# A change to a kernel

A Trainium2 kernel in Tile. Each change is traced through the code before it is run; then its result is given, and at the end why.

## The inputs

From the reference program:

~~~python
D_MODEL = 1024
BATCH = 1
SEQ = 2048
DEPTH = 1
D_DN = 512
DN_HEADS = 4
DN_HEAD_DIM = 128
CONV_WIDTH = 4
CHUNK = 64
D_ATT = 512
ATT_HEADS = 8
ATT_HEAD_DIM = 64
DILATED_PATTERNS = ((128, 1), (512, 4), (2048, 16))
N_BUCKETS = 32
MAX_DISTANCE = 2048
D_MIX = D_DN + D_ATT
D_IN = 4 * D_DN + 2 * DN_HEADS + 4 * D_ATT
EPS = 1e-6
kernel_name = "hybrid_deltanet_dilated_attention_layer"
_drawn_inputs = setup_inputs
def setup_inputs(seed: int = 0) -> dict:
    key = jax.random.key(seed)
    ks = jax.random.split(key, 11)
    x = jax.random.normal(ks[0], (BATCH, SEQ, D_MODEL), jnp.float32)
    norm_w = 1.0 + 0.1 * jax.random.normal(ks[1], (DEPTH, D_MODEL), jnp.float32)
    w_in = jax.random.normal(ks[2], (DEPTH, D_MODEL, D_IN), jnp.float32) * (D_MODEL ** -0.5)
    conv_w = jax.random.normal(ks[3], (DEPTH, CONV_WIDTH, 3 * D_DN), jnp.float32) * (CONV_WIDTH ** -0.5)
    a_log = jnp.log(jax.random.uniform(ks[4], (DEPTH, DN_HEADS), jnp.float32, minval=1.0, maxval=16.0))
    dt = jnp.exp(jax.random.uniform(ks[5], (DEPTH, DN_HEADS), jnp.float32,
                                    minval=math.log(1e-3), maxval=math.log(1e-1)))
    dt_bias = dt + jnp.log(-jnp.expm1(-dt))
    dn_norm_w = 1.0 + 0.1 * jax.random.normal(ks[6], (DEPTH, DN_HEAD_DIM), jnp.float32)
    q_norm_w = 1.0 + 0.1 * jax.random.normal(ks[7], (DEPTH, ATT_HEAD_DIM), jnp.float32)
    k_norm_w = 1.0 + 0.1 * jax.random.normal(ks[8], (DEPTH, ATT_HEAD_DIM), jnp.float32)
    rel_bias = 0.5 * jax.random.normal(ks[9], (ATT_HEADS, N_BUCKETS), jnp.float32)
    w_out = jax.random.normal(ks[10], (DEPTH, D_MIX, D_MODEL), jnp.float32) * (D_MIX ** -0.5)
    return {"x": x, "norm_w": norm_w, "w_in": w_in, "conv_w": conv_w, "a_log": a_log,
            "dt_bias": dt_bias, "dn_norm_w": dn_norm_w, "q_norm_w": q_norm_w,
            "k_norm_w": k_norm_w, "rel_bias": rel_bias, "w_out": w_out}
def setup_inputs(seed=0):
    import zlib
    import numpy as np
    out = dict(_drawn_inputs(seed))
    spreads = {}
    factors = {'q_norm_w': 8.0, 'k_norm_w': 8.0}
    for name, (base, spread) in spreads.items():
        noise = np.random.default_rng([zlib.crc32(name.encode()), seed]).standard_normal(out[name].shape)
        drawn = base * np.exp(spread * noise) if base else spread * noise
        out[name] = __import__('jax').numpy.asarray(drawn.astype(out[name].dtype))
    for name, factor in factors.items():
        out[name] = (out[name] * factor).astype(out[name].dtype)
    return out
~~~

## The kernel

This version passes the check below. Parts that the changes do not touch are left out, as marked.

~~~python
import math
from contextlib import ExitStack
import numpy as np
import concourse.bass as bass
import concourse.tile as tile
from concourse import mybir
F32 = mybir.dt.float32
F32R = mybir.dt.float32r
AF = mybir.ActivationFunctionType
ALU = mybir.AluOpType
AX = mybir.AxisListType
PSUM = bass.MemoryType.PSUM
DRAM = bass.MemoryType.DRAM
P = 128
S = 2048
D = 1024
KT = 8
NT = 16
EPS = 1e-6
NEG = -1.0e30
CH = 64
PR1A = (400000, 420000)
PE1A = 300000
PRINV = (440000, 760000)
PGATE = 1900000
PRPREP = 1200000
PROUT = 1000000
PJB = 2
SC1 = 3
QB, POB, FBB, PRB = 2, 2, 2, 3
CPE = ((0, 0, 0), (1, 1, 1))
EVE = (1, 1, 1)
PATT0 = 2400000
PSPLIT = 1950000
PATTERNS = ((128, 1), (512, 4), (2048, 16))
N_BUCKETS = 32
MAX_DISTANCE = 2048
# ... lines 38 to 48 left out
    id64 = (q == j)
    return np.concatenate([np.asarray(a, np.float32) for a in (ident, mneg, id64, tri, strict, even, odd)], 1)
def t5_bucket(dist):
    max_exact = N_BUCKETS // 2
    d = np.maximum(dist, 1).astype(np.float64)
    large = max_exact + (np.log(d / max_exact) / math.log(MAX_DISTANCE / max_exact)
                         * (N_BUCKETS - max_exact)).astype(np.int32)
    large = np.minimum(large, N_BUCKETS - 1)
    return np.where(dist < max_exact, dist, large).astype(np.int32)
def make_onehot():
    oh = np.zeros((N_BUCKETS + 1, 3, 256), np.float32)
    step = 191 - np.arange(256)
    ok = (step >= 0) & (step <= 128)
    for p, (_, r) in enumerate(PATTERNS):
        b = t5_bucket(np.clip(step, 0, 128) * r)
        oh[b[ok], p, np.nonzero(ok)[0]] = 1.0
        oh[N_BUCKETS, p, ~ok] = NEG
    return oh.reshape(N_BUCKETS + 1, 768)
def dap(t, off, dims):
    return bass.AP(tensor=t.tensor, offset=t.offset + off, ap=[list(d) for d in dims])
def hybrid(tc, xT, x, norm_w, w_in, conv_w, a_log, dt_bias, dn_norm_w, q_norm_w, k_norm_w,
# ... lines 70 to 72 left out
    def pool(name, bufs=1, side="left", space=None):
        g = tc.tile_pool(name=name, bufs=bufs, side=side, space=space) if space is not None else \
            tc.tile_pool(name=name, bufs=bufs, side=side)
        p = g.__enter__()
        opened.append(g)
        return p, g
    def close(g):
        opened.remove(g)
        g.__exit__(None, None, None)
    dma = nc.sync.dma_start
    dr, _ = pool("dr", space=DRAM)
    qkvT_d = [[dr.tile([P, 32, 2, CH], F32, name=f"cv{w}{p}") for p in range(2)] for w in range(3)]
    zs_d = dr.tile([S, 512], F32, name="zs_d")
    gate_d = [dr.tile([P, S], F32, name=f"gate{p}") for p in range(4)]
    rows_d = dr.tile([4, 4, S], F32, name="rows_d")
    rstd_d = dr.tile([1, S], F32, name="rstd_d")
    A_d = [dr.tile([2, 16, P, CH], F32, name=f"A{i}") for i in range(2)]
    Es_d = [dr.tile([2, 16, P, CH], F32, name=f"Es{i}") for i in range(2)]
    D0_d = [dr.tile([64, 32, 32], F32, name=f"D0{i}") for i in range(2)]
    qkT_d = [[dr.tile([P, S], F32, name=f"qk{w}{p}") for p in range(4)] for w in range(2)]
    v_d = dr.tile([S, 512], F32, name="v_d")
    y_d = dr.tile([S, 512], F32, name="y_d")
    bs_d = dr.tile([8, 3, 64 * 256], F32, name="bs_d")
    ml_d = [[dr.tile([2, 96, CH], F32, name=f"ml{h}{p}") for p in range(4)] for h in range(2)]
    F_d = [[dr.tile([3, 2, 1024], F32, name=f"F{h}{p}") for p in range(4)] for h in range(2)]
    mx_d = dr.tile([4, P, S], F32, name="mx_d")
    acc_d = dr.tile([S, D], F32, name="acc_d")
    cst, _ = pool("cst")
    cs = cst.tile([P, P + 2 * CH], F32, name="cs")
    ident, mneg, id64 = cs[:, :P], cs[:, P:P + CH], cs[:, P + CH:P + 2 * CH]
    nw = cst.tile([P, KT], F32, name="nw")
    cw = cst.tile([P, 12, 4], F32, name="cw")
    rstd = cst.tile([P, NT], F32, name="rstd")
    mhalf = cst.tile([P, 4], F32, name="mhalf")
    nc.vector.memset(mhalf, -0.5)
    phalf = cst.tile([P, 4], F32, name="phalf")
    nc.vector.memset(phalf, 0.5)
    ba = cst.tile([P, 8, NT], F32, name="ba")
    egl = [cst.tile([P, 64], F32, name=f"egl{i}") for i in range(2)]
    gc_u = cst.tile([P, 64], F32, name="gc_u")
    negc_u = cst.tile([P, 64], F32, name="negc_u")
    etl_u = cst.tile([P, 64], F32, name="etl_u")
    beta_u = cst.tile([P, 64], F32, name="beta_u")
    qw = cst.tile([P, 2], F32, name="qw")
    rs2 = cst.tile([P, NT], F32, name="rs2")
    ssqk = cst.tile([P, 64], F32, name="ssqk")
    sA_u = cst.tile([P, 64], F32, name="sA_u")
    ssqq = cst.tile([P, 64], F32, name="ssqq")
    ssqo = cst.tile([P, 64], F32, name="ssqo")
    xp0, xp0_g = pool("xp0", side="right")
    xp1, xp1_g = pool("xp1", side="left")
    xh, xl = {}, {}
    def alloc_x(tb, p_):
        xh[tb] = p_.tile([P, KT, 512], F32R, name=f"xh{tb % 2}")
        xl[tb] = p_.tile([P, KT, 512], F32R, name=f"xl{tb % 2}")
    for tb in range(4):
        alloc_x(tb, xp0 if tb < 2 else xp1)
    wp, wp_g = pool("wp", side="right")
    psA, psA_g = pool("psA", side="right", space=PSUM)
    def load_w(c0, n, eng, alt=None):
        ws = []
        for hf in range(2):
            raw = wp.tile([P, 4, 260], F32, name="wraw", bufs=2)
            dma(raw[:, :, :n], dap(w_in, hf * 512 * 4104 + c0, [[4104, P], [128 * 4104, 4], [1, n]]))
            if alt is not None and hf:
                wh = alt.tile([P, 4, 260], F32R, name="whz")
                wl = alt.tile([P, 4, 260], F32R, name="wlz")
            else:
                wh = wp.tile([P, 4, 260], F32R, name="wh", bufs=3)
                wl = wp.tile([P, 4, 260], F32R, name="wl", bufs=3)
            nc.scalar.activation(wh[:, :, :n], raw[:, :, :n], AF.Copy)
            eng.tensor_tensor(wl[:, :, :n], raw[:, :, :n], wh[:, :, :n].bitcast(F32), op=ALU.subtract)
            ws += [(wh, wl, k) for k in range(4)]
        return ws
    def proj_tok(ps, ws, tt, n):
        tb, o = divmod(tt, 4)
        for kt in range(KT):
            wh, wl, k = ws[kt]
            sh = xh[tb][:, kt, o * P:(o + 1) * P]
            sl = xl[tb][:, kt, o * P:(o + 1) * P]
            nc.tensor.matmul(ps[:, :n], sh, wh[:, k, :n], start=kt == 0, stop=False)
            nc.tensor.matmul(ps[:, :n], sh, wl[:, k, :n], start=False, stop=False)
            nc.tensor.matmul(ps[:, :n], sl, wh[:, k, :n], start=False, stop=kt == KT - 1)
    def proj_ch(ps, ws, c, tb):
        for kt in range(KT):
            wh, wl, k = ws[kt]
            nc.tensor.matmul(ps, wh[:, k, c * P:(c + 1) * P], xh[tb][:, kt, :], start=kt == 0, stop=False)
            nc.tensor.matmul(ps, wh[:, k, c * P:(c + 1) * P], xl[tb][:, kt, :], start=False, stop=False)
            nc.tensor.matmul(ps, wl[:, k, c * P:(c + 1) * P], xh[tb][:, kt, :], start=False, stop=kt == KT - 1)
    sp0, sp0_g = pool("sp0")
    dma(nw, norm_w)
    dnw_b = sp0.tile([P, P], F32, name="dnw_b")
    wz = [load_w(1536, 260, nc.vector), load_w(1796, 260, nc.vector, sp0)]
    nw_b = nw[:, :, None].to_broadcast([P, KT, P])
    def split_x(tt, p_, bufs):
        tb, o = divmod(tt, 4)
        xr = p_.tile([P, 1024], F32, name="big", bufs=bufs).rearrange("p (k c) -> p k c", k=KT)
        dma(xr, dap(xT, tt * P, [[S, P], [128 * S, KT], [1, P]]))
        nc.vector.tensor_tensor(xr, xr, nw_b, op=ALU.mult)
        hs = xh[tb][:, :, o * P:(o + 1) * P]
        nc.scalar.activation(hs, xr, AF.Copy)
        nc.vector.tensor_tensor(xl[tb][:, :, o * P:(o + 1) * P], xr, hs.bitcast(F32), op=ALU.subtract)
    for tt in range(NT):
        split_x(tt, sp0, 2)
        xn = sp0.tile([P, D], F32, name="xn", bufs=2)
        dma(xn, x[tt * P:(tt + 1) * P, :])
        ssq = sp0.tile([P, 1], F32, name="ssq", bufs=2)
        nc.scalar.activation(xn, xn, AF.Square, accum_out=ssq)
        nc.vector.tensor_scalar(ssq, ssq, 1.0 / D, EPS, op0=ALU.mult, op1=ALU.add)
        nc.gpsimd.tensor_tensor(rstd[:, tt:tt + 1], ssq, mhalf[:, :1], op=ALU.pow)
        zt = sp0.tile([P, 512], F32, name="zt", bufs=2)
        for b in range(2):
            ps = psA.tile([P, 512], F32, name="pj", bufs=PJB)
            proj_tok(ps, wz[b], tt, 260)
            n = 260 if b == 0 else 252
            if tt == 0 and b == 0:
                dma(dnw_b, dap(dn_norm_w, 0, [[0, P], [1, P]]))
                dma(cw, conv_w)
                dma(cs, consts[:, :P + 2 * CH])
                for w, src in enumerate((q_norm_w, k_norm_w)):
                    for s_ in range(2):
                        dma(qw[s_ * CH:(s_ + 1) * CH, w:w + 1], dap(src, 0, [[1, CH], [1, 1]]))
                nc.vector.tensor_scalar(qw[:, 0:1], qw[:, 0:1], 0.125, None, op0=ALU.mult)
            nc.scalar.activation(zt[:, b * 260:b * 260 + n], ps[:, :n], AF.Silu, scale=rstd[:, tt:tt + 1])
            if b:
                nc.vector.tensor_scalar(ba[:, :, tt], ps[:, 252:260], rstd[:, tt:tt + 1], None, op0=ALU.mult)
        nc.gpsimd.tensor_tensor(zt.rearrange("p (h d) -> p h d", h=4), zt.rearrange("p (h d) -> p h d", h=4),
                                dnw_b[:, None, :].to_broadcast([P, 4, P]), op=ALU.mult)
        dma(zs_d[tt * P:(tt + 1) * P, :], zt)
    rb = sp0.tile([N_BUCKETS + 1, 8], F32, name="rb")
    nc.vector.memset(rb, 1.0)
    dma(rb[:N_BUCKETS, :], rel_bias)
    oh = sp0.tile([N_BUCKETS + 1, 768], F32, name="oh")
    dma(oh, onehot)
    bv = sp0.tile([8, 3, 256], F32, name="bv")
    for i in range(2):
        pb = psA.tile([P, 512], F32, name="pm", bufs=1)
        n = 512 - 256 * i
        nc.tensor.matmul(pb[:8, :n], rb, oh[:, i * 512:i * 512 + n], start=True, stop=True)
        nc.vector.tensor_copy(bv.rearrange("p a b -> p (a b)")[:, i * 512:i * 512 + n], pb[:8, :n])
    for i in range(3):
        dma(dap(bs_d, i * 64 * 256, [[3 * 64 * 256, 8], [256, 64], [1, 256]]),
            bv[:, i, None, :].to_broadcast([8, 64, 256]))
    pr = psA.tile([P, 512], F32, name="pm", bufs=1)
    nc.tensor.transpose(pr[:NT, :P], rstd, ident)
    rr = sp0.tile([NT, P], F32, name="rr")
    nc.vector.tensor_copy(rr, pr[:NT, :P])
    dma(dap(rstd_d, 0, [[P, NT], [1, P]]), rr)
    close(sp0_g)
    spc, spc_g = pool("spc")
    rstd_b = spc.tile([P, S], F32, name="rstd_b")
    dma(rstd_b, dap(rstd_d, 0, [[0, P], [1, S]]))
    sp1, sp1_g = pool("sp1")
    msk = sp1.tile([P, 4, P], F32, name="msk")
    dma(msk.rearrange("p a b -> p (a b)"), consts[:, P + 2 * CH:])
    def small(name):
        return sp1.tile([P, 64], F32, name=name)
    bt = ba[:, 0:4, :].rearrange("p h t -> p (h t)")
    at = ba[:, 4:8, :]
    be = small("be")
    nc.scalar.activation(be, bt, AF.Exp, scale=-1.0)
    nc.vector.tensor_scalar(be, be, 1.0, None, op0=ALU.add)
    nc.vector.reciprocal(be, be)
    dtb = sp1.tile([P, 4], F32, name="dtb")
    dma(dtb, dap(dt_bias, 0, [[0, P], [1, 4]]))
    ea = sp1.tile([P, 4], F32, name="ea")
    dma(ea, dap(a_log, 0, [[0, P], [1, 4]]))
    nc.scalar.activation(ea, ea, AF.Exp)
    t_, mt, e_, d_, w_, w2, pl, g_ = (small(n) for n in ("t_", "mt", "e_", "d_", "w_", "w2", "pl", "g_"))
# ... lines 242 to 247 left out
    nc.vector.tensor_tensor(w_, e_, d_, op=ALU.mult)
    nc.vector.tensor_tensor(w2, w_, w_, op=ALU.mult)
# ... lines 250 to 252 left out
    nc.vector.scalar_tensor_tensor(pl, pl, 1.0, w_, op0=ALU.add, op1=ALU.mult)
# ... lines 254 to 257 left out
    pg = psA.tile([P, 512], F32, name="pm", bufs=1)
    for k in range(4):
        nc.tensor.matmul(pg[:, k * 64:(k + 1) * 64], msk[:, k], g_, start=True, stop=True)
    gct = sp1.tile([P, 2, 64], F32, name="gct")
# ... lines 262 to 264 left out
    pt_ = psA.tile([P, 512], F32, name="pm", bufs=1)
    for k, src in enumerate((gct[:, 0], gct[:, 1], be)):
        nc.tensor.transpose(pt_[:64, k * P:(k + 1) * P], src, ident)
    rw = sp1.tile([64, 4, P], F32, name="rw")
# ... lines 269 to 271 left out
    ul = sp1.tile([64, 3, P], F32, name="ul")
    for pair in range(2):
# ... lines 274 to 276 left out
    pu = psA.tile([P, 512], F32, name="pm", bufs=1)
# ... lines 278 to 287 left out
    def conv_proj(w, pair):
        ws = load_w(w * 512 + pair * 256, 256, nc.gpsimd)
        for c in range(2):
            ct = w * 4 + pair * 2 + c
            prev = None
            for tb in range(4):
                ps = psA.tile([P, 512], F32, name="pj", bufs=PJB)
                proj_ch(ps, ws, c, tb)
                u = spc.tile([P, 3 + 512], F32, name="cu", bufs=2)
# ... lines 297 to 302 left out
                y = spc.tile([P, 512], F32, name="cy", bufs=3)
# ... lines 304 to 309 left out
    def gate_proj(tbs, p_, rs):
        for g2 in range(2):
            ws = load_w(3592 + g2 * 256, 256, nc.gpsimd)
            for c in range(2):
                for i, tb in enumerate(tbs):
                    ps = psA.tile([P, 512], F32, name="pj", bufs=PJB)
                    proj_ch(ps, ws, c, tb)
                    y = p_.tile([P, 512], F32, name="cy", bufs=3)
                    nc.vector.tensor_tensor(y, ps, rs[:, i * 512:(i + 1) * 512], op=ALU.mult)
                    nc.scalar.activation(y, y, AF.Silu)
                    dma(gate_d[g2 * 2 + c][:, tb * 512:(tb + 1) * 512], y)
    for pair in range(2):
        conv_proj(1, pair)
    psD, psD_g = pool("psD", space=PSUM)
    def stage1a(pair, c0):
        hf, cc = divmod(c0, 16)
        u0 = pair * 32 + c0
        kT = mid.tile([P, 4, 2, CH], F32, name="kT1", bufs=1)
        dma(kT, qkvT_d[1][pair][:, c0:c0 + 4])
        gcr = mid.tile([P, 4 * CH], F32, name="t0", bufs=2)
        for s_ in range(2):
            dma(gcr[s_ * CH:(s_ + 1) * CH, :],
                dap(rows_d, (2 * pair + s_) * S + c0 * CH, [[0, CH], [1, 256]]))
        kk = psD.tile([P, 4, CH], F32, name="A", bufs=2)
# ... lines 334 to 339 left out
        a4 = mid.tile([P, 4 * CH], F32, name="t1", bufs=2).rearrange("p (u i) -> p u i", u=4)
        E = mid.tile([P, 4 * CH], F32, name="t2", bufs=3).rearrange("p (u i) -> p u i", u=4)
# ... lines 342 to 352 left out
        nc.vector.tensor_tensor(a4, kk, E, op=ALU.mult)
# ... lines 354 to 356 left out
    def inverse(hf):
        L = mid.tile([P, 1024], F32, name="big", bufs=3).rearrange("p (a b) -> p a b", a=32)
        Tt = mid.tile([P, 1024], F32, name="big", bufs=3).rearrange("p (a b) -> p a b", a=32)
        pr_ = mid.tile([P, 1024], F32, name="big", bufs=3).rearrange("p (a b) -> p a b", a=32)
# ... lines 361 to 369 left out
        D0 = pr_
# ... lines 371 to 374 left out
    for hf in range(2):
# ... lines 376 to 383 left out
        for pair in range(2):
            conv_proj(w, pair)
    gate_proj((2, 3), spc, rstd_b[:, 1024:])
    close(spc_g)
    close(xp1_g)
    dn, dn_g = pool("dn")
    sg, sg_g = pool("sg", side="right")
    rs0 = sg.tile([P, 1024], F32, name="rs0")
    dma(rs0, dap(rstd_d, 0, [[0, P], [1, 1024]]))
    tc.cur_priority = PGATE
    gate_proj((0, 1), sg, rs0)
    close(sg_g)
    def stage2(pair, c0):
        hf, cc = divmod(c0, 16)
        u0 = pair * 32 + c0
        m0 = pair * 32 + cc * 2
        g = {}
        kT = dn.tile([P, 4, 2, CH], F32, name="kT", bufs=3)
        qT = dn.tile([P, 4, 2, CH], F32, name="qT", bufs=2)
        vT = dn.tile([P, 4, 2, CH], F32, name="vT", bufs=1)
        dma(kT, qkvT_d[1][pair][:, c0:c0 + 4])
        dma(qT, qkvT_d[0][pair][:, c0:c0 + 4])
        dma(vT, qkvT_d[2][pair][:, c0:c0 + 4])
        Qd = dn.tile([P, 4, 2, CH], F32, name="Qd", bufs=3)
        for s_ in range(2):
            dma(Qd[:, :, s_], dap(rows_d, (12 + 2 * pair + s_) * S + c0 * CH, [[0, P], [CH, 4], [1, CH]]))
        nc.gpsimd.tensor_tensor(Qd, Qd, qT, op=ALU.mult)
        E = dn.tile([P, 4, CH], F32, name="E2", bufs=2)
        dma(E, Es_d[hf][pair, cc:cc + 4].rearrange("u p i -> p u i"))
        TT = dn.tile([P, 4, CH], F32, name="TT", bufs=3)
        D0 = dn.tile([P, 4, 32], F32, name="D0t", bufs=2)
        Xs = dn.tile([P, 4, 32], F32, name="Xs", bufs=1)
        dma(TT, A_d[hf][pair, cc:cc + 4].rearrange("u p i -> p u i"))
        for s_ in range(2):
            a = s_ * CH
            dma(D0[a:a + 32], dap(D0_d[hf], (m0 + s_) * 1024, [[32, 32], [2048, 4], [1, 32]]))
        px = psD.tile([P, 2, 4, 32], F32, name="A", bufs=2)
        for u in range(4):
            for s_ in range(2):
                a, b = s_ * CH, s_ * CH + 32
                nc.tensor.matmul(px[b:b + 32, 0, u], TT[a:a + 32, u, 32:64], D0[a:a + 32, u], start=True, stop=True)
        for s_ in range(2):
            b = s_ * CH + 32
            nc.vector.tensor_copy(Xs[b:b + 32], px[b:b + 32, 0])
        for u in range(4):
            for s_ in range(2):
                a, b = s_ * CH, s_ * CH + 32
                nc.tensor.matmul(px[a:a + 32, 1, u], Xs[b:b + 32, u], TT[b:b + 32, u, 32:64], start=True, stop=True)
        for s_ in range(2):
            a = s_ * CH
            nc.scalar.mul(TT[a:a + 32, :, 32:64], px[a:a + 32, 1], -1.0)
        pq = psD.tile([P, 2, 4, CH], F32, name="A", bufs=2)
        for u in range(4):
            for s_ in range(2):
                a = s_ * CH
                kc, qc = kT[:, u, s_], qT[:, u, s_]
                nc.tensor.matmul(pq[a:a + CH, 0, u], kc, qc, start=True, stop=True)
                nc.tensor.matmul(pq[a:a + CH, 1, u], qc, qc, start=True, stop=True)
        at_ = dn.tile([P, 4, CH], F32, name="at_", bufs=3)
        nc.vector.tensor_tensor(at_, pq[:, 0], E, op=ALU.mult)
        for u in range(4):
            nc.vector.tensor_tensor_reduce(out=E[:, u], in0=pq[:, 1, u], in1=id64, scale=1.0, scalar=0.0,
                                           op0=ALU.mult, op1=ALU.add, accum_out=ssqq[:, u0 + u:u0 + u + 1])
        sk = dn.tile([P, 2, 4], F32, name="sk", bufs=2)
        nc.vector.tensor_tensor(sk[:, 0], sA_u[:, u0:u0 + 4], etl_u[:, u0:u0 + 4], op=ALU.mult)
        nc.vector.tensor_scalar(sk[:, 1], ssqk[:, u0:u0 + 4], EPS, None, op0=ALU.add)
        nc.gpsimd.tensor_tensor(sk[:, 1], sk[:, 1], phalf[:, :4], op=ALU.pow)
        Ks = dn.tile([P, 4, P], F32, name="Ks", bufs=3)
        kV = dn.tile([P, 4, P], F32, name="kV", bufs=3)
        for w, (src, dst) in enumerate(((kT, Ks), (vT, kV))):
            tp = psD.tile([P, 4, P], F32, name="A", bufs=2)
            for u in range(4):
                nc.tensor.transpose(tp[:, u], src[:, u].rearrange("p s i -> p (s i)"), ident)
            if w == 0:
                nc.vector.tensor_tensor(dst, tp, sk[:, 0, :, None].to_broadcast([P, 4, P]), op=ALU.mult)
            else:
                for u in range(4):
                    nc.scalar.mul(dst[:, u], tp[:, u], sk[:, 1, u:u + 1])
        o4 = dn.tile([P, 4, P], F32, name="o4", bufs=2)
        return dict(kT=kT, Qd=Qd, TT=TT, at=at_, Ks=Ks, kV=kV, o4=o4)
    VNb = []
    for i in range(2):
        VNb.append([dn.tile([P, 2, P], F32, name=f"VN{i}{j}") for j in range(2)])
        for t in VNb[i]:
            nc.gpsimd.memset(t, 0.0)
    Sst = []
    for pair in range(2):
        s0 = dn.tile([P, 2, P], F32, name=f"S{pair}", bufs=2)
        nc.vector.memset(s0, 0.0)
        Sst.append(s0)
    def chain(pair, c, g):
        u = c % 4
        col = pair * 32 + c
        S0 = Sst[pair]
        pcs = psD.tile([P, 4, P], F32, name="C", bufs=2)
        pc, su = pcs[:, 0:2], pcs[:, 2:4]
        po = psD.tile([P, P], F32, name="O", bufs=1)
        for s_ in range(2):
            nc.tensor.matmul(pc[s_ * CH:(s_ + 1) * CH, 0], g["kT"][:, u, s_], S0[:, s_], start=True, stop=True)
        R = dn.tile([P, P], F32, name="R", bufs=2)
        nc.vector.scalar_tensor_tensor(R, pc[:, 0], negc_u[:, col:col + 1], g["kV"][:, u], op0=ALU.mult, op1=ALU.add)
        for s_ in range(2):
            a = slice(s_ * CH, (s_ + 1) * CH)
            nc.tensor.matmul(pc[a, 1], g["TT"][a, u], R[a], start=True, stop=True)
        VN = VNb[pair][c % 2]
        nc.vector.tensor_copy(VN[:CH, 0], pc[:CH, 1])
        nc.scalar.copy(VN[CH:, 1], pc[CH:, 1])
        nc.tensor.matmul(su, g["Ks"][:, u], VN, start=True, stop=True)
        S1 = dn.tile([P, 2, P], F32, name=f"S{pair}", bufs=2)
        for s_ in range(2):
            h = 2 * pair + s_
            nc.vector.scalar_tensor_tensor(S1[:, s_], S0[:, s_], egl[c % 2][:, h * NT + c // 2:h * NT + c // 2 + 1],
                                           su[:, s_], op0=ALU.mult, op1=ALU.add)
        Sst[pair] = S1
        for s_ in range(2):
            a = slice(s_ * CH, (s_ + 1) * CH)
            nc.tensor.matmul(po[a], g["Qd"][:, u, s_], S0[:, s_], start=True, stop=False)
            nc.tensor.matmul(po[a], g["at"][a, u], VN[a, s_], start=False, stop=True)
        jk = dn.tile([P, P], F32, name="jk", bufs=1)
        nc.scalar.copy(g["o4"][:, u], po)
        nc.scalar.activation(jk, po, AF.Square, accum_out=ssqo[:, col:col + 1])
    def dn_out(pair, c0, g):
        u0 = pair * 32 + c0
        zs = dn.tile([P, 4, P], F32, name="zs", bufs=1)
        for s_ in range(2):
            h = 2 * pair + s_
            dma(zs[s_ * CH:(s_ + 1) * CH], dap(zs_d, c0 * CH * 512 + h * P, [[512, CH], [CH * 512, 4], [1, P]]))
        f = dn.tile([P, 2, 4], F32, name="f", bufs=2)
        nc.vector.tensor_scalar(f[:, 0], ssqq[:, u0:u0 + 4], EPS, EPS * P, op0=ALU.add, op1=ALU.mult)
        nc.vector.scalar_tensor_tensor(f[:, 1], ssqo[:, u0:u0 + 4], 1.0 / P, f[:, 0], op0=ALU.mult, op1=ALU.add)
        nc.gpsimd.tensor_tensor(f[:, 1], f[:, 1], mhalf[:, :4], op=ALU.pow)
# ... lines 515 to 517 left out
        for s_ in range(2):
# ... lines 519 to 521 left out
    prio = {"chain": 1000000, "prep": PRPREP, "out": PROUT}
    def at_prio(k, f, *args):
        tc.cur_priority = prio[k]
        r = f(*args)
        prio[k] = tc.cur_priority
        return r
    G = {}
    for p_ in range(2):
        G[p_] = at_prio("prep", stage2, p_, 0)
    for c0 in range(0, 32, 4):
        cur = dict(G)
        for u in range(4):
            for p_ in range(2):
                at_prio("chain", chain, p_, c0 + u, cur[p_])
            if u == 0:
                for p_ in range(2):
                    if c0 + 4 < 32:
                        G[p_] = at_prio("prep", stage2, p_, c0 + 4)
        for p_ in range(2):
            at_prio("out", dn_out, p_, c0, cur[p_])
    close(psD_g)
    close(dn_g)
    late = []
    def att_post(w, g2, tt, ps):
        qn = mid.tile([P, 4 * CH], F32, name="t2", bufs=3)
        nc.scalar.copy(qn, ps)
        qn = qn.rearrange("p (h d) -> p h d", h=4)
        sq = mid.tile([P, 4 * CH], F32, name="t0", bufs=2).rearrange("p (h d) -> p h d", h=4)
        nc.gpsimd.tensor_tensor(sq, qn, qn, op=ALU.mult)
        ss = mid.tile([P, 4], F32, name="ss", bufs=4)
# ... lines 552 to 556 left out
        def rest():
            pt = psA.tile([P, 2, P], F32, name="pm", bufs=1)
            for j in range(2):
                nc.tensor.transpose(pt[:, j, :], qn[:, 2 * j:2 * j + 2, :].rearrange("p h d -> p (h d)"), ident)
            qs = mid.tile([P, 2, P], F32, name="qs", bufs=2)
            nc.scalar.mul(qs, pt, qw[:, w:w + 1])
            for j in range(2):
                dma(qkT_d[w][2 * g2 + j][:, tt * P:(tt + 1) * P], qs[:, j, :])
        late.append(rest)
    def att_proj(hf):
        for g2 in range(2):
            for w in (1, 0, 2):
                ws = load_w(2056 + w * 512 + g2 * 256, 256, nc.gpsimd)
                for tt in range(hf * 8, hf * 8 + 8):
                    ps = psA.tile([P, 512], F32, name="pj", bufs=PJB)
                    proj_tok(ps, ws, tt, 256)
                    ps = ps[:, :256]
                    if w == 2:
                        vs = mid.tile([P, 4 * CH], F32, name="t1", bufs=2)
# ... lines 576 to 587 left out
    for tb in (2, 3):
# ... lines 589 to 595 left out
    def att_half(at, kbuf, psT, psX, hf, p):
# ... lines 597 to 599 left out
        q1 = at.tile([P, 1024], F32, name="q1", bufs=QB)
# ... lines 601 to 603 left out
        bias = at.tile([P, 3, 192], F32, name="bias", bufs=2)
        for s_ in range(2):
# ... lines 606 to 608 left out
        ml = at.tile([P, 3, 2, 16], F32, name="ml", bufs=2)
        ops = []
        def psum(name, ring, nbuf):
            i = turn[name] = turn.get(name, -1) + 1
            ps = ring[i % len(ring)] if hf else psT
            return ps.tile([P, 384], F32, name=name, bufs=nbuf if ps is psT else 1)
        def block(pat, unit, subs, tr, cps, plan, V, pv, c0):
# ... lines 616 to 625 left out
            pr = at.tile([P, 384], F32, name="pr", bufs=PRB)
# ... lines 627 to 647 left out
        L, H, A_ = slice(0, 64), slice(64, P), slice(0, P)
        for pat, r in enumerate(R3):
            q, k = (t_.rearrange("p (i c) -> p c i", c=r) for t_ in (q1, k1))
            op = at.tile([P, 1024], F32, name=f"op{pat}", bufs=2)
            ops.append(op)
            V = None
            for tg in range(8):
                pv = PV
                if pat < 2:
# ... lines 657 to 661 left out
                    if r == 1 and tl % 4 == 0:
                        v0 = max(t - 1, 0)
                        n = t + 4 - v0
                        V = at.tile([P, 8, P], F32, name="V", bufs=2)
                        dma(V[:, :n], dap(v_d, v0 * P * 512 + p * P, [[512, P], [P * 512, n], [1, P]]))
                        vo = -v0
                    elif r == 4 and tl == 0:
                        V = at.tile([P, 8, P], F32, name="V", bufs=2)
# ... lines 670 to 684 left out
                else:
                    c = 2 * tg
                    if tg % 4 == 0:
                        V = at.tile([P, 8, P], F32, name="V", bufs=2)
# ... lines 689 to 712 left out
        mr = at.tile([96, P], F32, name="mr")
# ... lines 714 to 716 left out
        mm = at.tile([32, 3, 2, CH], F32, name="mm")
# ... lines 718 to 722 left out
        def nat(i, pat):
            return mm[:, pat, i].rearrange("p (c j) -> p j c", c=R3[pat])
        def shp(ap, pat):
            return ap.rearrange("p (j c) -> p j c", c=R3[pat])
        M = at.tile([32, CH], F32, name="M")
        e = at.tile([32, 3, CH], F32, name="e")
        lt = at.tile([32, CH], F32, name="lt")
        lp = at.tile([32, CH], F32, name="lp")
# ... lines 731 to 743 left out
        for qd in range(2):
            Fb = at.tile([P, 3, 512], F32, name="Fb", bufs=FBB)
            for s_ in range(2):
                dma(Fb[s_ * CH:(s_ + 1) * CH], dap(Fd, s_ * 1024 + qd * 512, [[0, CH], [2 * 1024, 3], [1, 512]]))
            gt = at.tile([P, 512], F32, name="gt", bufs=2)
# ... lines 749 to 758 left out
    at, at_g = pool("at")
    psT, psT_g = pool("psT", space=PSUM)
    K0 = at.tile([P, S], F32, name="K0")
    PV = psT.tile([P, 512], F32, name="pv", bufs=1)
    PT = [at.tile([P, 4, P], F32, name=f"pT{i}") for i in range(3)]
# ... lines 764 to 773 left out
    psX, psX_g = pool("psX", side="right", space=PSUM)
    tc.cur_priority = 3500000
    wo, wo_g = pool("wo", side="right")
    K1 = wo.tile([P, S], F32, name="K1")
    W = []
    for kt in range(KT):
        raw = wo.tile([P, D], F32, name="res", bufs=2)
        dma(raw, w_out[kt * P:(kt + 1) * P, :])
        wh = wo.tile([P, D], F32R, name=f"woh{kt}")
        wl = wo.tile([P, D], F32R, name=f"wol{kt}")
        nc.scalar.activation(wh, raw, AF.Copy)
        nc.vector.tensor_tensor(wl, raw, wh.bitcast(F32), op=ALU.subtract)
        W.append((wh, wl))
    def out_split(src, n, name="mh", bufs=3):
        mh = wo.tile([P, n, P], F32R, name=name, bufs=bufs)
        mlo = wo.tile([P, n, P], F32R, name=name + "l", bufs=bufs)
        nc.scalar.copy(mh, src)
        nc.vector.tensor_tensor(mlo, src, mh.bitcast(F32), op=ALU.subtract)
        return mh, mlo
    def out_mm(ps, bufs, tt, ops, res_src, dst):
        sl = slice(tt * P, (tt + 1) * P)
        res = wo.tile([P, D], F32, name="res", bufs=2)
        dma(res, res_src[sl, :])
        for b in range(2):
            cs_ = slice(b * 512, (b + 1) * 512)
            po = ps.tile([P, 512], F32, name="po", bufs=bufs)
            for i, (h, l, (wh, wl)) in enumerate(ops):
                nc.tensor.matmul(po, h, wh[:, cs_], start=i == 0, stop=False)
                nc.tensor.matmul(po, h, wl[:, cs_], start=False, stop=False)
                nc.tensor.matmul(po, l, wh[:, cs_], start=False, stop=i == len(ops) - 1)
            nc.vector.tensor_tensor(res[:, cs_], po, res[:, cs_], op=ALU.add)
        dma(dst[sl, :], res)
    def dn_ops(ps, name, bufs, tt):
        yt = wo.tile([P, 512], F32, name="yt", bufs=3)
        dma(yt, y_d[tt * P:(tt + 1) * P, :])
        yT = ps.tile([P, 512], F32, name=name, bufs=bufs).rearrange("p (k c) -> p k c", k=4)
        for k in range(4):
            nc.tensor.transpose(yT[:, k], yt[:, k * P:(k + 1) * P], ident)
        h, l = out_split(yT, 4)
        return [(h[:, k], l[:, k], W[k]) for k in range(4)]
    def att_ops(tt, n):
        mt = wo.tile([P, 512], F32, name="yt", bufs=3).rearrange("p (k c) -> p k c", k=4)
        dma(mt[:, :n], mx_d[:n, :, tt * P:(tt + 1) * P].rearrange("k p c -> p k c"))
        h, l = out_split(mt[:, :n], 4) if n == 4 else out_split(mt[:, :n], n, "mq", 3)
        return [(h[:, i], l[:, i], W[4 + i]) for i in range(n)]
    def last_ops(t0):
        mt = wo.tile([P, 512], F32, name="yt", bufs=3).rearrange("p (k c) -> p k c", k=4)
        dma(mt.rearrange("p a b -> p (a b)"), mx_d[3, :, t0 * P:(t0 + 4) * P])
        h, l = out_split(mt, 4, "mw", 2)
        return [[(h[:, i], l[:, i], W[7])] for i in range(4)]
    Q1, Q2 = range(8, 11), range(11, 16)
    tc.cur_priority = 4000000
    for tt in list(range(8)) + list(Q2):
        out_mm(psX, POB, tt, dn_ops(psX, "po", POB, tt), x, acc_d)
    tc.cur_priority = 5000000
    for p in range(4):
        att_half(at, [K0, K1], psT, psX, 1, p)
    tc.cur_priority = 6000000
    for tt in range(8):
        out_mm(psX, POB, tt, att_ops(tt, 4), acc_d, out)
    for tt in Q2:
        out_mm(psX, POB, tt, att_ops(tt, 3), acc_d, acc_d)
    close(psX_g)
    close(psT_g)
    psO, psO_g = pool("psO2", space=PSUM)
    q1 = [dn_ops(psO, "yT", 1, tt) + att_ops(tt, 3) for tt in Q1]
    last = last_ops(8) + last_ops(12)
    for tt, o in zip(Q1, q1):
        out_mm(psO, 7, tt, o + last[tt - 8], x, out)
    for tt in Q2:
        out_mm(psO, 7, tt, last[tt - 8], acc_d, out)
    for g in reversed(list(opened)):
        close(g)
def kernel(x, norm_w, w_in, conv_w, a_log, dt_bias, dn_norm_w, q_norm_w, k_norm_w, rel_bias, w_out):
    import concourse.bacc as _bacc
    from concourse.bass_utils import run_bass_kernel_spmd as _run
    f = np.ascontiguousarray
    arrays = dict(
        xT=f(np.asarray(x)[0].T), x=f(np.asarray(x)[0]),
        norm_w=f(np.asarray(norm_w)[0].reshape(KT, P).T), w_in=f(np.asarray(w_in)[0]),
        conv_w=f(np.asarray(conv_w)[0].reshape(4, 12, P).transpose(2, 1, 0)),
        a_log=f(a_log), dt_bias=f(dt_bias), dn_norm_w=f(dn_norm_w), q_norm_w=f(q_norm_w), k_norm_w=f(k_norm_w),
        rel_bias=f(np.asarray(rel_bias).T), w_out=f(np.asarray(w_out)[0]),
        consts=make_consts(), onehot=make_onehot())
    nc = _bacc.Bacc("TRN2", target_bir_lowering=False, num_devices=1)
    args = {k: nc.dram_tensor("in_" + k, a.shape, mybir.dt.from_np(a.dtype), kind="ExternalInput").ap()
            for k, a in arrays.items()}
    out = nc.dram_tensor("out_0_dram", (S, D), F32, kind="ExternalOutput").ap()
    with tile.TileContext(nc, schedule_with_timeline_sim=True) as tc:
        hybrid(tc, **args, out=out)
    r = _run(nc, [{"in_" + k: a for k, a in arrays.items()}], core_ids=[0])
    return np.asarray(r.results[0]["out_0_dram"]).reshape(1, S, D)
~~~

## The check

Each version is built for the chip and then run in the instruction-level simulator with its race detector on. The run must end, and the outputs must be finite and agree with the reference within bounds. A version can fail by a data race, a semaphore race, a deadlock, NaN or inf, wrong values, a read of memory that it has not written, or a refusal by the build. The simulator fills memory that was never written with NaN and refuses most reads of bytes that still belong to an earlier tile. Tile gives a tile its slot at its first write; tiles of one tag take their slots in the order in which the code first writes them, while other ready work may be reordered; a deadlock over slots is found when the kernel is built. The race detector takes semaphore waits and drains, with what follows from them, as order. Queue order serves between TensorE's matmuls and transposes, except in the row-tile case below; on another engine it does not order a compute instruction's write after an earlier compute instruction's read, whatever the distance. It also counts as data races, when nothing orders them, two engines on one PSUM bank and 32-partition quadrant, reads included; two matmuls from different row tiles of one tiling mode into one bank and quadrant; and two Pool instructions in which different Q7 cores both read or both write the same 16 partitions, the cores being counted from each operand's start partition. A wait on an engine's compute instruction covers its earlier compute instructions. Most reads of SBUF or PSUM bytes last written under another tensor's name are refused, padding included.

## Change 1, to the kernel above

~~~diff
--- before.py
+++ after.py
@@ -25,13 +25,15 @@
 PGATE = 1900000
 PRPREP = 1200000
 PROUT = 1000000
+VNE = 0
+SUM = 0
 PJB = 2
 SC1 = 3
 QB, POB, FBB, PRB = 2, 2, 2, 3
 CPE = ((0, 0, 0), (1, 1, 1))
 EVE = (1, 1, 1)
 PATT0 = 2400000
-PSPLIT = 1950000
+PSPLIT = 2500000
 PATTERNS = ((128, 1), (512, 4), (2048, 16))
 N_BUCKETS = 32
 MAX_DISTANCE = 2048
@@ -132,7 +134,7 @@
     def load_w(c0, n, eng, alt=None):
         ws = []
         for hf in range(2):
-            raw = wp.tile([P, 4, 260], F32, name="wraw", bufs=2)
+            raw = (wp if alt is None else alt).tile([P, 4, 260], F32, name="wraw", bufs=2)
             dma(raw[:, :, :n], dap(w_in, hf * 512 * 4104 + c0, [[4104, P], [128 * 4104, 4], [1, n]]))
             if alt is not None and hf:
                 wh = alt.tile([P, 4, 260], F32R, name="whz")
@@ -144,15 +146,14 @@
             eng.tensor_tensor(wl[:, :, :n], raw[:, :, :n], wh[:, :, :n].bitcast(F32), op=ALU.subtract)
             ws += [(wh, wl, k) for k in range(4)]
         return ws
-    def proj_tok(ps, ws, tt, n):
+    def proj_tok(ps, ws, tt, n, by_part=False):
         tb, o = divmod(tt, 4)
-        for kt in range(KT):
-            wh, wl, k = ws[kt]
-            sh = xh[tb][:, kt, o * P:(o + 1) * P]
-            sl = xl[tb][:, kt, o * P:(o + 1) * P]
-            nc.tensor.matmul(ps[:, :n], sh, wh[:, k, :n], start=kt == 0, stop=False)
-            nc.tensor.matmul(ps[:, :n], sh, wl[:, k, :n], start=False, stop=False)
-            nc.tensor.matmul(ps[:, :n], sl, wh[:, k, :n], start=False, stop=kt == KT - 1)
+        jobs = [(kt, x_, w_) for kt in range(KT) for x_, w_ in ((xh, 0), (xh, 1), (xl, 0))]
+        if by_part:
+            jobs = [jobs[3 * kt + i] for i in (0, 2, 1) for kt in range(KT)]
+        for j, (kt, x_, w_) in enumerate(jobs):
+            w = ws[kt][w_][:, ws[kt][2], :n]
+            nc.tensor.matmul(ps[:, :n], x_[tb][:, kt, o * P:(o + 1) * P], w, start=j == 0, stop=j == len(jobs) - 1)
     def proj_ch(ps, ws, c, tb):
         for kt in range(KT):
             wh, wl, k = ws[kt]
@@ -162,18 +163,24 @@
     sp0, sp0_g = pool("sp0")
     dma(nw, norm_w)
     dnw_b = sp0.tile([P, P], F32, name="dnw_b")
-    wz = [load_w(1536, 260, nc.vector), load_w(1796, 260, nc.vector, sp0)]
-    nw_b = nw[:, :, None].to_broadcast([P, KT, P])
-    def split_x(tt, p_, bufs):
+    def split_x(tt, p_, bufs, parts=1):
         tb, o = divmod(tt, 4)
         xr = p_.tile([P, 1024], F32, name="big", bufs=bufs).rearrange("p (k c) -> p k c", k=KT)
-        dma(xr, dap(xT, tt * P, [[S, P], [128 * S, KT], [1, P]]))
-        nc.vector.tensor_tensor(xr, xr, nw_b, op=ALU.mult)
-        hs = xh[tb][:, :, o * P:(o + 1) * P]
-        nc.scalar.activation(hs, xr, AF.Copy)
-        nc.vector.tensor_tensor(xl[tb][:, :, o * P:(o + 1) * P], xr, hs.bitcast(F32), op=ALU.subtract)
+        hs, ls = (t[tb][:, :, o * P:(o + 1) * P] for t in (xh, xl))
+        n = KT // parts
+        for i in range(parts):
+            k = slice(i * n, (i + 1) * n)
+            dma(xr[:, k], dap(xT, tt * P + i * n * 128 * S, [[S, P], [128 * S, n], [1, P]]))
+        for i in range(parts):
+            k = slice(i * n, (i + 1) * n)
+            nc.vector.tensor_tensor(xr[:, k], xr[:, k], nw[:, k, None].to_broadcast([P, n, P]), op=ALU.mult)
+            nc.scalar.activation(hs[:, k], xr[:, k], AF.Copy)
+            nc.vector.tensor_tensor(ls[:, k], xr[:, k], hs[:, k].bitcast(F32), op=ALU.subtract)
+    split_x(0, sp0, 2, 2)
+    wz = [load_w(1536, 260, nc.vector), load_w(1796, 260, nc.gpsimd, sp0)]
     for tt in range(NT):
-        split_x(tt, sp0, 2)
+        if tt:
+            split_x(tt, sp0, 2)
         xn = sp0.tile([P, D], F32, name="xn", bufs=2)
         dma(xn, x[tt * P:(tt + 1) * P, :])
         ssq = sp0.tile([P, 1], F32, name="ssq", bufs=2)
@@ -183,10 +190,11 @@
         zt = sp0.tile([P, 512], F32, name="zt", bufs=2)
         for b in range(2):
             ps = psA.tile([P, 512], F32, name="pj", bufs=PJB)
-            proj_tok(ps, wz[b], tt, 260)
+            proj_tok(ps, wz[b], tt, 260, tt == 0)
             n = 260 if b == 0 else 252
             if tt == 0 and b == 0:
                 dma(dnw_b, dap(dn_norm_w, 0, [[0, P], [1, P]]))
+            if tt == 3 and b == 0:
                 dma(cw, conv_w)
                 dma(cs, consts[:, :P + 2 * CH])
                 for w, src in enumerate((q_norm_w, k_norm_w)):
@@ -199,20 +207,6 @@
         nc.gpsimd.tensor_tensor(zt.rearrange("p (h d) -> p h d", h=4), zt.rearrange("p (h d) -> p h d", h=4),
                                 dnw_b[:, None, :].to_broadcast([P, 4, P]), op=ALU.mult)
         dma(zs_d[tt * P:(tt + 1) * P, :], zt)
-    rb = sp0.tile([N_BUCKETS + 1, 8], F32, name="rb")
-    nc.vector.memset(rb, 1.0)
-    dma(rb[:N_BUCKETS, :], rel_bias)
-    oh = sp0.tile([N_BUCKETS + 1, 768], F32, name="oh")
-    dma(oh, onehot)
-    bv = sp0.tile([8, 3, 256], F32, name="bv")
-    for i in range(2):
-        pb = psA.tile([P, 512], F32, name="pm", bufs=1)
-        n = 512 - 256 * i
-        nc.tensor.matmul(pb[:8, :n], rb, oh[:, i * 512:i * 512 + n], start=True, stop=True)
-        nc.vector.tensor_copy(bv.rearrange("p a b -> p (a b)")[:, i * 512:i * 512 + n], pb[:8, :n])
-    for i in range(3):
-        dma(dap(bs_d, i * 64 * 256, [[3 * 64 * 256, 8], [256, 64], [1, 256]]),
-            bv[:, i, None, :].to_broadcast([8, 64, 256]))
     pr = psA.tile([P, 512], F32, name="pm", bufs=1)
     nc.tensor.transpose(pr[:NT, :P], rstd, ident)
     rr = sp0.tile([NT, P], F32, name="rr")
@@ -392,12 +386,26 @@
     dma(rs0, dap(rstd_d, 0, [[0, P], [1, 1024]]))
     tc.cur_priority = PGATE
     gate_proj((0, 1), sg, rs0)
+    rb = sg.tile([N_BUCKETS + 1, 8], F32, name="rb")
+    nc.vector.memset(rb, 1.0)
+    dma(rb[:N_BUCKETS, :], rel_bias)
+    oh = sg.tile([N_BUCKETS + 1, 768], F32, name="oh")
+    dma(oh, onehot)
+    bv = sg.tile([8, 3, 256], F32, name="bv")
+    for i in range(2):
+        pb = psA.tile([P, 512], F32, name="pm", bufs=1)
+        n = 512 - 256 * i
+        nc.tensor.matmul(pb[:8, :n], rb, oh[:, i * 512:i * 512 + n], start=True, stop=True)
+        nc.vector.tensor_copy(bv.rearrange("p a b -> p (a b)")[:, i * 512:i * 512 + n], pb[:8, :n])
+    for i in range(3):
+        dma(dap(bs_d, i * 64 * 256, [[3 * 64 * 256, 8], [256, 64], [1, 256]]),
+            bv[:, i, None, :].to_broadcast([8, 64, 256]))
     close(sg_g)
     def stage2(pair, c0):
         hf, cc = divmod(c0, 16)
         u0 = pair * 32 + c0
         m0 = pair * 32 + cc * 2
-        g = {}
+        g0 = c0 // 2 + pair
         kT = dn.tile([P, 4, 2, CH], F32, name="kT", bufs=3)
         qT = dn.tile([P, 4, 2, CH], F32, name="qT", bufs=2)
         vT = dn.tile([P, 4, 2, CH], F32, name="vT", bufs=1)
@@ -408,42 +416,46 @@
         for s_ in range(2):
             dma(Qd[:, :, s_], dap(rows_d, (12 + 2 * pair + s_) * S + c0 * CH, [[0, P], [CH, 4], [1, CH]]))
         nc.gpsimd.tensor_tensor(Qd, Qd, qT, op=ALU.mult)
+        q2 = dn.tile([P, 4, 2, CH], F32, name="q2", bufs=1)
+        nc.gpsimd.tensor_tensor(q2, qT, qT, op=ALU.mult)
         E = dn.tile([P, 4, CH], F32, name="E2", bufs=2)
         dma(E, Es_d[hf][pair, cc:cc + 4].rearrange("u p i -> p u i"))
-        TT = dn.tile([P, 4, CH], F32, name="TT", bufs=3)
+        TT = TTb[g0 % 3]
         D0 = dn.tile([P, 4, 32], F32, name="D0t", bufs=2)
         Xs = dn.tile([P, 4, 32], F32, name="Xs", bufs=1)
-        dma(TT, A_d[hf][pair, cc:cc + 4].rearrange("u p i -> p u i"))
         for s_ in range(2):
             a = s_ * CH
+            dma(TT[a:a + CH, :, a:a + CH], A_d[hf][pair, cc:cc + 4, a:a + CH].rearrange("u p i -> p u i"))
             dma(D0[a:a + 32], dap(D0_d[hf], (m0 + s_) * 1024, [[32, 32], [2048, 4], [1, 32]]))
         px = psD.tile([P, 2, 4, 32], F32, name="A", bufs=2)
         for u in range(4):
             for s_ in range(2):
                 a, b = s_ * CH, s_ * CH + 32
-                nc.tensor.matmul(px[b:b + 32, 0, u], TT[a:a + 32, u, 32:64], D0[a:a + 32, u], start=True, stop=True)
+                nc.tensor.matmul(px[b:b + 32, 0, u], TT[a:a + 32, u, b:b + 32], D0[a:a + 32, u], start=True, stop=True)
         for s_ in range(2):
             b = s_ * CH + 32
             nc.vector.tensor_copy(Xs[b:b + 32], px[b:b + 32, 0])
         for u in range(4):
             for s_ in range(2):
                 a, b = s_ * CH, s_ * CH + 32
-                nc.tensor.matmul(px[a:a + 32, 1, u], Xs[b:b + 32, u], TT[b:b + 32, u, 32:64], start=True, stop=True)
-        for s_ in range(2):
-            a = s_ * CH
-            nc.scalar.mul(TT[a:a + 32, :, 32:64], px[a:a + 32, 1], -1.0)
+                nc.tensor.matmul(px[a:a + 32, 1, u], Xs[b:b + 32, u], TT[b:b + 32, u, b:b + 32], start=True, stop=True)
+        for s_ in range(2):
+            a, b = s_ * CH, s_ * CH + 32
+            nc.scalar.mul(TT[a:a + 32, :, b:b + 32], px[a:a + 32, 1], -1.0)
         pq = psD.tile([P, 2, 4, CH], F32, name="A", bufs=2)
         for u in range(4):
             for s_ in range(2):
                 a = s_ * CH
-                kc, qc = kT[:, u, s_], qT[:, u, s_]
-                nc.tensor.matmul(pq[a:a + CH, 0, u], kc, qc, start=True, stop=True)
-                nc.tensor.matmul(pq[a:a + CH, 1, u], qc, qc, start=True, stop=True)
-        at_ = dn.tile([P, 4, CH], F32, name="at_", bufs=3)
-        nc.vector.tensor_tensor(at_, pq[:, 0], E, op=ALU.mult)
+                nc.tensor.matmul(pq[a:a + CH, 0, u], kT[:, u, s_], qT[:, u, s_], start=True, stop=True)
         for u in range(4):
-            nc.vector.tensor_tensor_reduce(out=E[:, u], in0=pq[:, 1, u], in1=id64, scale=1.0, scalar=0.0,
-                                           op0=ALU.mult, op1=ALU.add, accum_out=ssqq[:, u0 + u:u0 + u + 1])
+            for s_ in range(2):
+                a = s_ * CH
+                nc.tensor.matmul(pq[a:a + CH, 1, 0, u:u + 1], q2[:, u, s_], ones1, start=True, stop=True)
+        at_ = ATb[g0 % 3]
+        for s_ in range(2):
+            a = slice(s_ * CH, (s_ + 1) * CH)
+            nc.vector.tensor_tensor(at_[a, :, a], pq[a, 0], E[a], op=ALU.mult)
+        nc.vector.tensor_copy(ssqq[:, u0:u0 + 4], pq[:, 1, 0, 0:4])
         sk = dn.tile([P, 2, 4], F32, name="sk", bufs=2)
         nc.vector.tensor_tensor(sk[:, 0], sA_u[:, u0:u0 + 4], etl_u[:, u0:u0 + 4], op=ALU.mult)
         nc.vector.tensor_scalar(sk[:, 1], ssqk[:, u0:u0 + 4], EPS, None, op0=ALU.add)
@@ -461,11 +473,14 @@
                     nc.scalar.mul(dst[:, u], tp[:, u], sk[:, 1, u:u + 1])
         o4 = dn.tile([P, 4, P], F32, name="o4", bufs=2)
         return dict(kT=kT, Qd=Qd, TT=TT, at=at_, Ks=Ks, kV=kV, o4=o4)
-    VNb = []
-    for i in range(2):
-        VNb.append([dn.tile([P, 2, P], F32, name=f"VN{i}{j}") for j in range(2)])
-        for t in VNb[i]:
+    ones1 = dn.tile([P, 1], F32, name="ones1")
+    nc.gpsimd.memset(ones1, 1.0)
+    TTb, ATb = [], []
+    for i in range(3):
+        for lst, nm in ((TTb, "TT"), (ATb, "at")):
+            t = dn.tile([P, 4, P], F32, name=f"{nm}{i}")
             nc.gpsimd.memset(t, 0.0)
+            lst.append(t)
     Sst = []
     for pair in range(2):
         s0 = dn.tile([P, 2, P], F32, name=f"S{pair}", bufs=2)
@@ -476,29 +491,34 @@
         col = pair * 32 + c
         S0 = Sst[pair]
         pcs = psD.tile([P, 4, P], F32, name="C", bufs=2)
-        pc, su = pcs[:, 0:2], pcs[:, 2:4]
-        po = psD.tile([P, P], F32, name="O", bufs=1)
+        pos = psD.tile([P, 2, P], F32, name="O", bufs=1)
+        if SUM:
+            pc, su, po = pcs[:, 0:2], (pcs[:, 2], pos[:, 0]), pcs[:, 3]
+        else:
+            pc, su, po = pcs[:, 0:2], (pcs[:, 2], pos[:, 1]), pos[:, 0]
         for s_ in range(2):
             nc.tensor.matmul(pc[s_ * CH:(s_ + 1) * CH, 0], g["kT"][:, u, s_], S0[:, s_], start=True, stop=True)
         R = dn.tile([P, P], F32, name="R", bufs=2)
         nc.vector.scalar_tensor_tensor(R, pc[:, 0], negc_u[:, col:col + 1], g["kV"][:, u], op0=ALU.mult, op1=ALU.add)
+        nc.tensor.matmul(pc[:, 1], g["TT"][:, u], R, start=True, stop=True)
+        VN = dn.tile([P, P], F32, name=f"VN{pair}", bufs=2)
+        if VNE:
+            nc.scalar.copy(VN, pc[:, 1])
+        else:
+            nc.vector.tensor_copy(VN, pc[:, 1])
         for s_ in range(2):
             a = slice(s_ * CH, (s_ + 1) * CH)
-            nc.tensor.matmul(pc[a, 1], g["TT"][a, u], R[a], start=True, stop=True)
-        VN = VNb[pair][c % 2]
-        nc.vector.tensor_copy(VN[:CH, 0], pc[:CH, 1])
-        nc.scalar.copy(VN[CH:, 1], pc[CH:, 1])
-        nc.tensor.matmul(su, g["Ks"][:, u], VN, start=True, stop=True)
+            nc.tensor.matmul(su[s_], g["Ks"][a, u], VN[a], start=True, stop=True)
         S1 = dn.tile([P, 2, P], F32, name=f"S{pair}", bufs=2)
         for s_ in range(2):
             h = 2 * pair + s_
             nc.vector.scalar_tensor_tensor(S1[:, s_], S0[:, s_], egl[c % 2][:, h * NT + c // 2:h * NT + c // 2 + 1],
-                                           su[:, s_], op0=ALU.mult, op1=ALU.add)
+                                           su[s_], op0=ALU.mult, op1=ALU.add)
         Sst[pair] = S1
         for s_ in range(2):
             a = slice(s_ * CH, (s_ + 1) * CH)
             nc.tensor.matmul(po[a], g["Qd"][:, u, s_], S0[:, s_], start=True, stop=False)
-            nc.tensor.matmul(po[a], g["at"][a, u], VN[a, s_], start=False, stop=True)
+        nc.tensor.matmul(po, g["at"][:, u], VN, start=False, stop=True)
         jk = dn.tile([P, P], F32, name="jk", bufs=1)
         nc.scalar.copy(g["o4"][:, u], po)
         nc.scalar.activation(jk, po, AF.Square, accum_out=ssqo[:, col:col + 1])
@@ -533,10 +553,8 @@
         for u in range(4):
             for p_ in range(2):
                 at_prio("chain", chain, p_, c0 + u, cur[p_])
-            if u == 0:
-                for p_ in range(2):
-                    if c0 + 4 < 32:
-                        G[p_] = at_prio("prep", stage2, p_, c0 + 4)
+            if c0 + 4 < 32 and u in (0, 3):
+                G[u // 3] = at_prio("prep", stage2, u // 3, c0 + 4)
         for p_ in range(2):
             at_prio("out", dn_out, p_, c0, cur[p_])
     close(psD_g)
@@ -790,9 +808,9 @@
         nc.scalar.copy(mh, src)
         nc.vector.tensor_tensor(mlo, src, mh.bitcast(F32), op=ALU.subtract)
         return mh, mlo
-    def out_mm(ps, bufs, tt, ops, res_src, dst):
+    def out_mm(ps, bufs, tt, ops, res_src, dst, rp, rb):
         sl = slice(tt * P, (tt + 1) * P)
-        res = wo.tile([P, D], F32, name="res", bufs=2)
+        res = rp.tile([P, D], F32, name="res", bufs=rb)
         dma(res, res_src[sl, :])
         for b in range(2):
             cs_ = slice(b * 512, (b + 1) * 512)
@@ -802,7 +820,10 @@
                 nc.tensor.matmul(po, h, wl[:, cs_], start=False, stop=False)
                 nc.tensor.matmul(po, l, wh[:, cs_], start=False, stop=i == len(ops) - 1)
             nc.vector.tensor_tensor(res[:, cs_], po, res[:, cs_], op=ALU.add)
-        dma(dst[sl, :], res)
+            if rp is not wo:
+                dma(dst[sl, cs_], res[:, cs_])
+        if rp is wo:
+            dma(dst[sl, :], res)
     def dn_ops(ps, name, bufs, tt):
         yt = wo.tile([P, 512], F32, name="yt", bufs=3)
         dma(yt, y_d[tt * P:(tt + 1) * P, :])
@@ -824,24 +845,25 @@
     Q1, Q2 = range(8, 11), range(11, 16)
     tc.cur_priority = 4000000
     for tt in list(range(8)) + list(Q2):
-        out_mm(psX, POB, tt, dn_ops(psX, "po", POB, tt), x, acc_d)
+        out_mm(psX, POB, tt, dn_ops(psX, "po", POB, tt), x, acc_d, wo, 2)
     tc.cur_priority = 5000000
     for p in range(4):
         att_half(at, [K0, K1], psT, psX, 1, p)
     tc.cur_priority = 6000000
     for tt in range(8):
-        out_mm(psX, POB, tt, att_ops(tt, 4), acc_d, out)
+        out_mm(psX, POB, tt, att_ops(tt, 4), acc_d, out, wo, 2)
     for tt in Q2:
-        out_mm(psX, POB, tt, att_ops(tt, 3), acc_d, acc_d)
-    close(psX_g)
+        out_mm(psX, POB, tt, att_ops(tt, 3), acc_d, acc_d, wo, 2)
     close(psT_g)
     psO, psO_g = pool("psO2", space=PSUM)
+    close(at_g)
+    tl, tl_g = pool("tl")
     q1 = [dn_ops(psO, "yT", 1, tt) + att_ops(tt, 3) for tt in Q1]
     last = last_ops(8) + last_ops(12)
     for tt, o in zip(Q1, q1):
-        out_mm(psO, 7, tt, o + last[tt - 8], x, out)
+        out_mm(psO, 4, tt, o + last[tt - 8], x, out, tl, 8)
     for tt in Q2:
-        out_mm(psO, 7, tt, last[tt - 8], acc_d, out)
+        out_mm((psO, psX)[tt % 2], (4, POB)[tt % 2], tt, last[tt - 8], acc_d, out, tl, 8)
     for g in reversed(list(opened)):
         close(g)
 def kernel(x, norm_w, w_in, conv_w, a_log, dt_bias, dn_norm_w, q_norm_w, k_norm_w, rel_bias, w_out):
~~~

### Trace

1. The diff, hunk by hunk.
- Constants: `VNE = SUM = 0`; `PSPLIT` 1950000 → 2500000.
- `load_w`: `wraw` comes from `alt` when one is given.
- `proj_tok`: job list, with a second order under `by_part`.
- `split_x`: parts, and tile 0 moved before `wz`; second `wz` on gpsimd; `cw`, `cs`, `qw` loads moved to tt 3.
- Bias block (`rb`, `oh`, `bv`, `pm`, `bs_d`) moved from `sp0` to `sg`.
- `stage2`: `TTb`/`ATb` fixed block-diagonal buffers, `q2`, `ones1`, new `ssqq` path.
- `chain`: `pos` has two halves, `su` is split over two banks, TT and at matmuls are full size, `VN` rotates.
- Loop: `stage2` for pair 1 is issued at u 3.
- Tail: `out_mm` takes a pool; `psX` stays open, `at` is closed, `tl` is opened, `po` has 4 bufs.

2. `proj_tok`. The normal list is, per kt, (xh,wh), (xh,wl), (xl,wh): the old order. `by_part` takes `jobs[3*kt+i]` for i 0, 2, 1, so 24 distinct jobs. `start` at j 0 and `stop` at j 23 make one group in one bank. The sum is the same apart from rounding.

3. `split_x(0, sp0, 2, 2)`: n is 4 and k slices are 0:4 and 4:8. The DRAM offset is `i*4*128*S`, which matches kt 4. Both halves of `xr`, `hs` and `ls` are written before a matmul reads them. `dma(nw, norm_w)` stands earlier. Calls for tt 1..15 use one part.

4. Are moved constants read too early? `ident` is first used in `nc.tensor.transpose(pr[:NT, :P], rstd, ident)`, after the loop. `cw` and `qw` are used by conv and attention. `dnw_b` is still loaded at tt 0 before its multiply. All have a writer first.

5. Space in `sp0`: `dnw_b` 512, `wraw` 8320, `whz`+`wlz` 8320, `big` 8192, `xn` 8192, `ssq` 64, `zt` 4096, `rr` 512 gives 38208 bytes. `cst` is about 4544, the x pools 131072, `wp` 33280. Total 207104 against about 208 KiB usable (by the Trainium skill's SBUF page), leaving about 5,700 bytes. The growth is 8320 − 6176 = 2144. It fits, lines 70 to 72 being out of sight.

6. Space for `dn` plus `sg`. `dn`: kT 6144, qT 4096, vT 2048, Qd 6144, q2 2048, E2 2048, D0t 1024, Xs 512, Ks 6144, kV 6144, o4 4096, six fixed buffers 12288, S 4096, R 1024, VN 2048, jk 512, zs 2048, small ones about 160: 62624 bytes. `sg`: 4096 + 6144 + 32 + 3072 + 3072 = 16416. Together 79040. The closed `xp1` and `spc` held at least 65536 + 8192 + 4160 + 6144 = 84032. That leaves 4992 bytes by this bound alone; part of `dn_out` is left out and may hold another tile. The bound is the old peak rather than the limit, so no overflow is shown.

7. Bias block. `rb` gets memset then DMA, `oh` a DMA, `bv` columns 0:512 and 512:768. `bs_d` is attention bias, used after this point. `psA` is still open. The block precedes `close(sg_g)`.

8. `TTb` rotation: `g0 = c0//2 + pair` gives 0, 1 for c0 0; 2, 3 for c0 4; 14, 15 for c0 28. Mod 3 the indices are 0, 1, 2, 0, ..., 2, 0. Does index 3 overwrite pair 0's group while it is read? It is issued at u 3, after `chain(0, 3)`, the last reader of buffer 0. At c0 4, u 0, g0 4 reuses buffer 1, last read by `chain(1, 3)`. Tile orders the DMA behind those matmul reads. For c0 28 no prep is issued. The order also suits the three-slot tags, so no slot cycle appears.

9. Off-diagonal bytes. Each of the six [P,4,128] tiles has a full memset to 0 before the first `stage2` call. Later writes are only `TT[a:a+CH, :, a:a+CH]`, `TT[a:a+32, :, b:b+32]` and `at_[a, :, a]`: all in the diagonal blocks. For s_ 1: a 64, b 96, columns 96:128 are the old 32:64. The full product `TT[:, u]` with `R` equals the two old 64-row products, and NaN from unwritten bytes cannot enter.

10. `px` quadrants: rows 0 → quadrant 1, rows 64 → 3, then rows 32 → 0, rows 96 → 2. No quadrant receives two row tiles.

11. `ssqq`: lhsT `q2[:, u, s_]` is [128, 64], `ones1` [128, 1], output `pq[a:a+CH, 1, 0, u:u+1]`. Columns 256..259 are written on all 128 partitions, and the copy reads just those. The value is the sum over d of q², the former diagonal. Every group is a single matmul, so cleared bits cost nothing.

12. `chain` row tiles. `su[0]` (rows 0:64) writes the `pcs` bank and `su[1]` (rows 64:128) writes the `pos` bank. All others into those banks contract over 128 rows. Later rotations keep row tile 0 in C and row tile 64 in O. No conflicting pair arises.

13. Can `su[1]` with `start=True` clear the bits of `po`, which shares its bank? In code order `su[1]` comes first, then DVE reads it into `S1`, then `po[a]` starts, then `at` accumulates. If `po` started early, the clear would lose its partial sum. Tile serializes DVE and TensorE on one bank of one tensor, so the `po` start stays behind the DVE read of `su[1]`, which follows its write. Both `po[a]` starts touch different quadrants, so their bits survive until the full-width `start=False` matmul. The same tracking keeps DVE's read and ScalarE's reads of `po` apart.

14. Operands: `S1` has one PSUM input; `VN` is fully written before `VN[a]` is read; gpsimd touches no PSUM. PSUM during the chain: psA 3, A 2, C 2, O 1, eight banks; `pos` is 1 KiB.

15. Tail. `psO` takes yT 1 + po 4 = 5 banks, with `psX` still open, so `psX` may hold 3. Printed: `po` 2, plus one per name taken through `psum()` with `psX` in its ring. Those names are in the left-out part of `block`. Closing `at` under an open PSUM pool matches `close(xp1_g)` with `psD` open. `tl` needs 32 KiB, less than the three `op` tags with q1 and K0 (40 KiB).

16. Halves `dst[sl, cs_]` together cover the row block. Res tiles are 3 + 5 = 8. Q2 alternates psX, psO, psX, psO, psX with 2 and 4 bufs. `acc_d` reads follow tracked writes. `PSPLIT` changes only priority; the lines using it are left out.

17. Weighing: no printed line leads to a fault. The riskiest new access is `su[1]` sharing the bank with the `po` group, closed by the ordered DVE read in `nc.vector.scalar_tensor_tensor(S1[:, s_], ...)`. Remaining doubts are the bank count of `psX` and the unseen priority effects. A pass is expected.

Verdict before the run: it passes the check (chance of passing: 83 in 100).

### Result

The version passed the check.

## Why change 1 passed

A near version deadlocked:

~~~text
DeadlockException: Deadlock detected!
Tile zs_4828 (needed by I-4829, InstDMACopy from kernel.py::530) is waiting for a slot of tag 'zs' (without tag= or offset=, a tile's tag is its name) of pool 'dn' (bufs=1); all of that tag's slots are held by zs_4815.
Tile kT_4612 (needed by I-4615, InstDMACopy from kernel.py::412) is waiting for a slot of tag 'kT' (without tag= or offset=, a tile's tag is its name) of pool 'dn' (bufs=3); all of that tag's slots are held by kT_4323, kT_4406, kT_4529.
[cut]
~~~

From that version to this one:

~~~diff
--- before.py
+++ after.py
@@ -554,8 +554,6 @@
             for p_ in range(2):
                 at_prio("chain", chain, p_, c0 + u, cur[p_])
-            if u == 0:
-                for p_ in range(2):
-                    if c0 + 4 < 32:
-                        G[p_] = at_prio("prep", stage2, p_, c0 + 4)
+            if c0 + 4 < 32 and u in (0, 3):
+                G[u // 3] = at_prio("prep", stage2, u // 3, c0 + 4)
         for p_ in range(2):
             at_prio("out", dn_out, p_, c0, cur[p_])
~~~

The easiest break is reuse of `TTb`/`ATb`. With `g0 = c0 // 2 + pair`, pair 1's next group takes index `(c0//2 + 3) % 3`, the buffer pair 0's current group is using. The printed version issues that `stage2` at u 3, after `chain(0, c0+3)`, so every old read precedes the new write in code order.

The near version issues it at u 0. Then `chain(0, c0+1)` reads `g["at"]` after `stage2(1, c0+4)` has rewritten it. That write needs `pq`, made from the new `kT`. The message shows the new `kT` waiting while three tiles hold all slots; the oldest, likely pair 0's first group, is read until `chain(0, 3)`. That chain is likely held up by the single `O` slot, which waits for the `at` matmul: a cycle. The message names the `kT` wait; the link through `ATb` and `O` follows from the code. The `zs` wait is likely downstream, as `dn_out` needs the chains' outputs.

The kernel before the change also called both at u 0, but `TT` and `at_` were fresh tiles of a three-slot tag, so the chains kept reading their own tile. The rule comes from the code and the build message: a fixed tile is ordered by code position and has no rotation.

On a chip. No chip run of this version is shown, and a pass in the simulator leaves that open.

The trace in hindsight. Step 8 decided it: it ran `g0` mod 3, found index 3 landing on pair 0's buffer, and closed it by the call at u 3 after `chain(0, 3)`. The sums recount: 207104 and about 5,700 in step 5, 79040 and 4992 in step 6, eight banks in step 14. Step 17 ranked the `su[1]` bank sharing as riskiest, while the near version shows the call position was at least as delicate. Steps 5, 6, 15 and 16 leaned on left-out lines (other pools, `dn_out`, the `psX` names, `PSPLIT`); the pass settles that the build finds the space and banks and that the priorities cause no deadlock.

To carry over. When rotating tiles are replaced by fixed buffers indexed by hand, check that every call that rewrites a buffer stands in the code after the last read of its old contents. A position that was safe with fresh tiles can close a slot cycle.
